# A change to a kernel

A Trainium2 kernel in raw Bass. Each change is traced through the code before it is run; then its result is given, and at the end why.

## The inputs

From the reference program:

~~~python
D_MODEL = 1024
BATCH = 1
SEQ = 256
DEPTH = 2
DEC_BATCH = 8
DEC_SEQ = 1
PAST_LEN = 1024
PAGE_SIZE = 128
PLE_DIM = 256
SSD_EXPAND = 2
SSD_D_INNER = SSD_EXPAND * D_MODEL
SSD_HEADDIM = 64
SSD_HEADS = SSD_D_INNER // SSD_HEADDIM
SSD_GROUPS = 4
SSD_HPG = SSD_HEADS // SSD_GROUPS
SSD_STATE = 128
SSD_CONV = 4
SSD_CHUNK = 128
SSD_CONV_DIM = SSD_D_INNER + 2 * SSD_GROUPS * SSD_STATE
SSD_IN_DIM = SSD_D_INNER + SSD_CONV_DIM + SSD_HEADS
NSA_HEADS = 16
NSA_KV_HEADS = 4
NSA_REP = NSA_HEADS // NSA_KV_HEADS
NSA_HEAD_DIM = D_MODEL // NSA_HEADS
NSA_BLOCK = 64
NSA_TOP_BLOCKS = 16
NSA_WINDOW = 512
NSA_QBLK = 16
NSA_KV_SLOTS = 4
NSA_IN_DIM = NSA_HEADS * NSA_HEAD_DIM + 6 * NSA_KV_HEADS * NSA_HEAD_DIM + 3 * NSA_HEADS
N_EXPERTS = 16
N_EXPERT_GROUPS = 4
EXPERTS_PER_GROUP = N_EXPERTS // N_EXPERT_GROUPS
MOE_TOP_K = 2
D_FF_EXPERT = 512
N_SSD_LAYERS = (DEPTH + 1) // 2
N_NSA_LAYERS = DEPTH // 2
DEEPNORM_ALPHA = (2.0 * DEPTH) ** 0.25
LN_EPS = 1e-5
~~~

The reference program's inputs, by name, type and shape:

~~~text
x_prompt: float32 [1, 256, 1024]
x_sample: float32 [8, 1, 1024]
state_ssm: float32 [1, 8, 32, 64, 128]
state_conv: float32 [1, 8, 3, 3072]
cache_kv: float32 [1, 80, 128, 4, 4, 64]
cache_win: float32 [1, 8, 512, 2, 4, 64]
page_table: int32 [8, 8]
p_prompt: float32 [2, 1, 256, 256]
p_sample: float32 [2, 8, 1, 256]
ssd_w_in: float32 [1, 1024, 5152]
ssd_conv_w: float32 [1, 4, 3072]
ssd_conv_b: float32 [1, 3072]
ssd_dt_bias: float32 [1, 32]
ssd_a_log: float32 [1, 32]
ssd_d: float32 [1, 32]
ssd_norm_g: float32 [1, 2048]
ssd_w_out: float32 [1, 2048, 1024]
nsa_w_in: float32 [1, 1024, 2608]
nsa_pos_w: float32 [1, 2, 64, 4]
nsa_w_out: float32 [1, 1024, 1024]
ln1_g: float32 [2, 1024]
ln1_b: float32 [2, 1024]
ln2_g: float32 [2, 1024]
ln2_b: float32 [2, 1024]
router_w: float32 [1024, 16]
router_bias: float32 [16]
moe_w_gate: float32 [2, 16, 1024, 512]
moe_w_up: float32 [2, 16, 1024, 512]
moe_w_down: float32 [2, 16, 512, 1024]
ple_proj: float32 [2, 256, 1024]
ple_gate: float32 [2, 1024, 1024]
~~~

## The kernel

This version passes the check below. Parts that the changes do not touch are left out, as marked.

~~~python
from contextlib import ExitStack
import numpy as np
import concourse.bass as bass
from concourse import mybir
F32 = mybir.dt.float32
I32 = mybir.dt.int32
ALU = mybir.AluOpType
ACT = mybir.ActivationFunctionType
AX = mybir.AxisListType
P = 128
D = 1024
KD = D // P
SEQ = 256
DB = 8
T = SEQ + DB
# ... lines 16 to 19 left out
JC = CD // P
AH, AKV, REP, BLK, WIN, PAST, PAGE = 16, 4, 4, 64, 512, 1024, 128
NPG = PAST // PAGE
NBP = PAST // BLK
QS = 64 ** -0.5
KVT = 6 * AKV * 64 // P
NE, FF, EG = 16, 512, 4
CH = 4096
# ... lines 28 to 30 left out
class Chain:
    def __init__(self, sem):
        self.sem, self.n = sem, 0
    def __call__(self, eng, ins):
        self.n += 1
        ins.then_inc(self.sem, 1)
        eng.wait_ge(self.sem, self.n)
def trunk(nc, I, O):
    root = ExitStack()
    with root:
        def sem(name):
            return root.enter_context(nc.semaphore(name))
        def keep(name, shape, dt=F32):
            return root.enter_context(nc.sbuf_tensor(name, shape, dt))
# ... lines 45 to 60 left out
        dve_step, act_step, pool_step = (Chain(sem(n)) for n in ("dve_step", "act_step", "pool_step"))
        ld_const, ld_u = sem("ld_const"), [sem(f"ld_unit{n}") for n in range(8)]
        ld_chunk = [sem("ld_chunk0"), sem("ld_chunk1")]
        chunk_count = [0, 0]
        stored = sem("stored")
        n_stored = [0]
        chunk = [ring[:, 1, c * CH:(c + 1) * CH] for c in range(3)]
        def load_chunk(sp, c, src):
            sp.dma_start(chunk[c][:, 0:src.shape[1]], src).then_inc(ld_chunk[c], 16)
        def store(eng, dst, src):
            n_stored[0] += 16
            eng.dma_start(dst, src).then_inc(stored, 16)
        proj_done, proj_taken = sem("proj_done"), sem("proj_taken")
        x_rows = [nc.dram_tensor(f"x_rows{L}", [T, D], F32, kind="Internal").ap() for L in range(2)]
        def load_unit(sp, L, n, dst):
            i, r = n // 6, n % 6
            src = I[("moe_w_gate", "moe_w_up", "moe_w_down")[r // 2]][NE * L + 2 * i + r % 2] if i < NE // 2 else I["ple_gate"][2 * L + r]
            sp.dma_start(dst, src).then_inc(ld_u[n % 8], 16)
        ld_cmp, c_used = [sem(f"ld_cmp{n}") for n in range(3)], sem("c_used")
        cmp_slot = lambda b: (b + 2) % 3
        cmp_buffer = lambda b: ring[:, 0, cmp_slot(b) * CH:(cmp_slot(b) + 1) * CH].rearrange("p (n c t) -> p n c t", n=NPG, c=4)
        def page_number(sp, i):
            return sp.value_load(ptab[0:1, i:i + 1], min_val=0, max_val=I["cmp_pages"].shape[0] - 1)
        def load_cmp(sp, b, page):
            for n in range(NPG):
                sp.dma_start(cmp_buffer(b)[:, n], I["cmp_pages"][bass.ds(page[b * NPG + n], 1)].rearrange("a p c t -> (a p) c t")).then_inc(ld_cmp[cmp_slot(b)], 16)
# ... lines 87 to 93 left out
            return 16 * (L * (7 if n % 8 < 2 else 6) + n // 8 + 1)
        ln_sems = [sem("ln_" + n) for n in ("mean", "cent", "sq", "var", "sqrt", "norm", "out")]
        router_sems = [sem("r_" + n) for n in ("log", "sig", "turn", "gate", "rank", "slots", "xtr", "xtok", "idx", "tok", "rows", "got", "over", "row0", "row1")]
# ... lines 97 to 102 stand in the diff
            return ssd_sems[-1]
        with ExitStack() as ssd:
            def sb(name, shape, dt=F32):
                return ssd.enter_context(nc.sbuf_tensor(name, shape, dt))
# ... lines 107 to 151 left out
            pt = [ssd.enter_context(nc.psum_tensor(f"ss{i}", [P, 512], F32)) for i in range(8)]
# ... lines 153 to 159 left out
            o_done, o_taken, d0, t0 = proj_done, proj_taken, JC + 1, 2 * JC + 1
            taken = lambda m: 2 * m + 1
            read_by = [min(NPC, 8 + 3 * (i + 1) // 2 if i < 8 else 20 + 2 * (i - 7)) for i in range(NPAIR)]
            new_by = [min(2 * i, 16) if i < 9 else 16 + i - 8 if i < 14 else 21 + 3 * (i - 13) for i in range(NPAIR)]
# ... lines 164 to 175 stand in the diff
            ld_b = [stage_sem(f"s_ld_b{n}") for n in range(2)]
            ld_c = [stage_sem(f"s_ld_c{n}") for n in range(2)]
            ld_w = [stage_sem(f"s_ld_w{n}") for n in range(8)]
# ... lines 179 to 183 left out
            with nc.Block() as block:
                @block.sync
                def _(sp):
                    def load_wk(c):
                        sp.dma_start(wk[c % 3], I["ssd_w_in"][wk_src[c]]).then_inc(ld_wk[c % 3], 16)
                    def load_state(b):
                        sp.dma_start(std[b % 4], I["state_ssm"][b].rearrange("(j p) n -> p j n", p=P)).then_inc(ld_sd[b % 4], 16)
                    def store_state(b):
                        sp.wait_ge(new_state, 4 * (b + 1))
                        sp.dma_start(O["ssm_sample"][b].rearrange("(j p) n -> p j n", p=P), std[b % 4]).then_inc(st_out[b % 4], 16)
# ... lines 194 to 201 left out
                    def load_w(n):
                        sp.dma_start(w_at[n], I["ssd_w_out"][n]).then_inc(ld_w[n], 16)
                    sp.dma_start(xT[:], I["xT"].rearrange("(k p) t -> p k t", p=P)).then_inc(ld_x, 16)
                    sp.dma_start(wdt.rearrange("p k n -> p (k n)"), I["ssd_w_dt"]).then_inc(ld_dt, 16)
                    load_wk(0)
                    for dst, name in ((convp, "conv_params"), (taps[:, :, 0:3, :], "conv_state"),
# ... lines 208 to 211 left out
                        sp.dma_start(dst, I[name]).then_inc(ld_const, 16)
                    sp.dma_start(wb[:], I["pos_w"]).then_inc(ld_pos, 16)
                    sp.dma_start(ptab[:], I["page_table"]).then_inc(ld_pos, 16)
                    load_wk(1)
                    load_wk(2)
                    sp.dma_start(hsel, I["hsel"]).then_inc(ld_hsel, 16)
# ... lines 218 to 227 left out
                    sp.dma_start(O["conv_prompt"], lastp[:]).then_inc(conv_out, 16)
                    sp.dma_start(O["conv_sample"], taps[:, :, 1:4, :]).then_inc(conv_out, 16)
# ... lines 230 to 260 left out
                    load_unit(sp, 0, 4, ring[:, 1, CH:2 * CH])
                    sp.wait_ge(st_taken, NG)
                    store(sp, O["ssm_prompt"].rearrange("(j p) n -> p j n", p=P), stp)
# ... lines 264 to 267 left out
                    load_unit(sp, 0, 5, ring[:, 1, 2 * CH:3 * CH])
                    for n, c in enumerate((1, 2, 0)):
                        sp.wait_ge(w_read, n + 1)
                        load_unit(sp, 0, c, ring[:, 0, c * CH:(c + 1) * CH])
# ... lines 272 to 278 stand in the diff
                    def to_end(g):
                        pool.wait_ge(y_done, 8 * g + 8)
                        if g == 0:
# ... lines 282 to 290 left out
                    def add_squares(g):
# ... lines 292 to 294 left out
                        G.tensor_tensor(s[:, 0], s[:, 0], s[:, 1], ALU.add).then_inc(sq_sum, 1)
# ... lines 296 to 306 left out
                    G.tensor_tensor(s[:, :, 0], s[:, :, 0], s[:, :, 1], ALU.add).then_inc(s_sum, 1)
# ... lines 308 to 312 left out
                def _(act):
# ... lines 314 to 317 left out
                    def take_z(j):
                        act.wait_ge(z_done, j + 1)
                        A(zs[:, j, :], z_bank[:, 0:T], ACT.Copy).then_inc(z_taken, 1)
# ... lines 321 to 333 left out
                    def root(g):
                        act.wait_ge(ms_done, g + 1)
                        A(rr[:, g, :], ms_bank[g][:, 0:T], ACT.Sqrt, scale=1.0 / 512, bias=epst[:, 0:1]).then_inc(sqrt_done, 1)
# ... lines 337 to 348 left out
                    for m in range(1, NT):
# ... lines 350 to 353 left out
                        A(raw[:, m % 2, 3:SEQ + 3], pt[m % 4][:, 0:SEQ], ACT.Copy).then_inc(tile_taken, 1)
                        A(taps[:, j, 3, :], pt[m % 4][:, SEQ:T], ACT.Copy).then_inc(tile_taken, 1)
# ... lines 356 to 396 left out
                    act.wait_ge(s_gated, 1)
# ... lines 398 to 401 left out
                    root(1)
                    for g in range(NG):
                        act.wait_ge(st_done, g + 1)
# ... lines 405 to 411 stand in the diff
                def _(pe):
                    tr, mm = nc.tensor.transpose, nc.tensor.matmul
# ... lines 414 to 499 left out
                    def mean_square(g):
                        pe.wait_ge(sq_sum, g + 1)
                        if g == 0:
                            pe.wait_ge(s_sum, 1)
# ... lines 504 to 507 left out
                        if g == 3:
                            pe.wait_ge(sqrt_done, 3)
                        mm(ms_bank[g][:, 0:T], ones[:], zs[:, 4 * g, :], start=True, stop=True).then_inc(ms_done, 1)
# ... lines 511 to 519 left out
                    def out_part(m, g):
                        if m == 0:
                            pe.wait_ge(y_ready, 4 * g + 4)
                        for k in range(4 * g, 4 * g + 4):
# ... lines 524 to 527 left out
                            if m == KD - 1 and k in (5, 9, 13):
                                last.then_inc(w_read, 1)
# ... lines 530 to 598 left out
                def _(dve):
# ... lines 600 to 735 left out
                    V.tensor_tensor(c3, c3, zs[:, :, SEQ:T], ALU.mult).then_inc(s_gated, 1)
                    y_out(JX - 1)
                    def normalize(g):
                        dve.wait_ge(sqrt_done, g + 1)
                        dve.wait_ge(sq_done, g + 1)
                        dve_step(dve, V.reciprocal(rr[:, g, :], rr[:, g, :]))
                        for j in range(4 * g, 4 * g + 4):
                            V.scalar_tensor_tensor(cv[:, j, :], cv[:, j, :], normg[:, j:j + 1], rr[:, g, :], ALU.mult, ALU.mult).then_inc(y_ready, 1)
                    dve.wait_ge(s_sum, 1)
# ... lines 745 to 755 left out
        class Norm:
            def __init__(self, L, which, src, sq, rs, pm, pv):
                self.src, self.sq, self.rs, self.pm, self.pv = src, sq, rs, pm, pv
                self.use = 2 * L + which
                self.g, self.b = lnp[:, L, 2 * which, :], lnp[:, L, 2 * which + 1, :]
            def pe(self, pe, ready=None):
                s_mean, s_cent, s_sq, s_var, s_sqrt, s_rs, s_out = ln_sems
                for k in range(KD):
                    if ready is not None:
                        ready(k)
                    last = nc.tensor.matmul(self.pm[:, 0:T], ones[:], self.src[:, k, :], start=k == 0, stop=k == KD - 1)
                last.then_inc(s_mean, 1)
                for k in range(KD):
# ... lines 769 to 781 stand in the diff
            def dve(self, dve):
                s_mean, s_cent, s_sq, s_var, s_sqrt, s_rs, s_out = ln_sems
                V = nc.vector
                dve.wait_ge(s_mean, self.use + 1)
                dve_step(dve, V.tensor_scalar(self.rs[:, 0, :], self.pm[:, 0:T], 1.0 / D, None, ALU.mult))
                for k in range(KD):
                    V.tensor_tensor(self.src[:, k, :], self.src[:, k, :], self.rs[:, 0, :], ALU.subtract).then_inc(s_cent, 1)
# ... lines 789 to 792 left out
                for k in range(KD):
                    V.tensor_tensor(self.src[:, k, :], self.src[:, k, :], self.rs[:, 0, :], ALU.mult).then_inc(s_rs, 1)
            def out_ready(self, eng, k):
                eng.wait_ge(ln_sems[-1], KD * self.use + k + 1)
        CAP = 64
        def tail(L, out=None):
            ld_p, e_done, e_sig, e_out, e_proj, e_pre = ple_sems
            r_log, r_sig, r_turn, r_gate, r_rank, r_slots, r_xtr, r_xtok, r_idx, r_tok, r_rows, r_got, r_over, r_row0, r_row1 = router_sems
            gathered, packed, gu_done, silu_ok, hid_ok, turned, ht_ok, down_done, ys_ok, sc_done, acc_ok = moe_sems
            tile3 = [(0, P), (P, P), (SEQ, DB)]
            NF, NP2 = FF // P, NE // 2
            n1, n2, n8 = NP2 * L, 2 * NP2 * L, 8 * NP2 * L
            with ExitStack() as st:
                def sb(name, shape, dt=F32):
                    return st.enter_context(nc.sbuf_tensor(f"{name}{L}", shape, dt))
                ple = sb("ple_projected", [P, KD, T])
# ... lines 809 to 811 left out
                gto = sb("gates_over", [NE, T])
# ... lines 813 to 824 left out
                sel1 = sb("slot_onehot", [P, 3, NE * CAP])
                idxf, idxi, gcol = sb("slot_token", [P, NP2]), sb("slot_token_int", [P, NP2], I32), sb("slot_gate", [P, NP2])
                pT = ring2[:, 0, 0:2 * T].rearrange("p (k t) -> p k t", k=2)
                wple = ring2[:, 0, 2 * T:2 * T + 2 * D].rearrange("p (k n) -> p k n", k=2)
                scT = sg[0:NE, 0:T]
                xtok = [xrow[:, 0, :], xrow[:, 1, :], ys[:]]
# ... lines 831 to 834 left out
                gb = [st.enter_context(nc.psum_tensor(f"mg{L}{n}", [P, 512], F32)) for n in range(2)]
                hb = [st.enter_context(nc.psum_tensor(f"mh{L}{n}", [P, 512], F32)) for n in range(2)]
                ob = [st.enter_context(nc.psum_tensor(f"mo{L}{n}", [P, 512], F32)) for n in range(4)]
                ln_a = Norm(L, 0, xT, acc, rs, gb[0], gb[1])
                ln_b = Norm(L, 1, acc, xT, rs, hb[0], hb[1])
                unit = lambda n: ring[:, (n % 8) // 3, ((n % 8) % 3) * CH:((n % 8) % 3 + 1) * CH] if n % 8 < 6 else ring2[:, n % 8 - 6, :]
                row = [r_row0, r_row1]
# ... lines 842 to 845 left out
                def overflow(eng, body, first=None, last=None):
                    n = eng.value_load(most[0:1, 0:1], min_val=0, max_val=T)
                    with eng.If(n > CAP):
                        if first is not None:
                            first()
                        with eng.Fori(0, NE) as e:
                            body(e)
                        if last is not None:
                            last()
                with nc.Block() as block:
                    @block.sync
                    def _(sp):
                        sp.dma_start(pT, I["pT"][L].rearrange("(k p) t -> p k t", p=P)).then_inc(ld_p, 16)
                        sp.dma_start(wple, I["ple_proj"][L].rearrange("p (k n) -> p k n", k=2)).then_inc(ld_p, 16)
# ... lines 860 to 868 stand in the diff
                                sp.wait_ge(gu_done, n2 + 2 * i + 1 + r // 2)
# ... lines 870 to 881 stand in the diff
                        if L == 0:
                            page = [page_number(sp, n) for n in range(2 * NPG)]
                            load_cmp(sp, 0, page)
                            sp.wait_ge(ln_sems[0], 2 * L + 2)
                            for c in range(2):
                                load_chunk(sp, c, I["nsa_w_in"][c])
                            sp.wait_ge(e_done, 4)
                            load_cmp(sp, 1, page)
                        if out is not None:
                            for m in range(0, KD, 2):
                                sp.wait_ge(e_out, KD * L + m + 2)
                                store(sp, out[:, m:m + 2, :], xT[:, m:m + 2, :])
                    @block.tensor
# ... lines 895 to 900 stand in the diff
                        last.then_inc(r_log, 1)
                        def turn_x(c):
# ... lines 903 to 919 stand in the diff
                        for q, (t0, n) in enumerate(tile3):
                            last = tr(hb[1][0:n, q * NE:(q + 1) * NE], scT[:, t0:t0 + n], ident[0:NE, 0:NE])
# ... lines 922 to 929 stand in the diff
                            for p in range(q):
                                mm(hb[0][0:n, q * NE:(q + 1) * NE], ones[:, 0:n], insel[:, p, :], start=p == 0, stop=False)
                            mm(hb[0][0:n, q * NE:(q + 1) * NE], tri[0:n, 0:n], insel[0:n, q, :], start=q == 0, stop=True)
                        for q, (t0, n) in enumerate(tile3):
                            last = mm(hb[0][:, 3 * NE:4 * NE], ones[0:n, :], insel[0:n, q, :], start=q == 0, stop=q == 2)
                        last.then_inc(r_rank, 1)
                        def slot_tokens(i, bank, at):
# ... lines 937 to 959 stand in the diff
                                for k in range(4):
                                    last = tr(gb[a][:, k * P:(k + 1) * P], xrow[:, i % 2, (4 * a + k) * P:(4 * a + k + 1) * P], ident[:])
                                last.then_inc(gathered, 1)
                        def landed(n):
# ... lines 964 to 975 stand in the diff
                                last.then_inc(gu_done, 1)
                        def turn(i):
# ... lines 978 to 980 left out
                            for f in range(NF):
                                last = tr(ob[0][:, f * P:(f + 1) * P], hid[:, f * P:(f + 1) * P], ident[:])
                            last.then_inc(turned, 1)
                        def down(i):
                            pe.wait_ge(ht_ok, n1 + i + 1)
                            if i >= 1:
                                pe.wait_ge(ys_ok, n2 + 2 * i)
                            for s in range(2):
                                landed(6 * i + 4 + s)
                            for a in range(2):
                                for k in range(NF):
                                    for s in range(2):
                                        o = k * D + a * 512
                                        last = mm(ob[2 + a][s * CAP:(s + 1) * CAP, :], ht[:, k, s * CAP:(s + 1) * CAP], unit(6 * i + 4 + s)[:, o:o + 512],
                                                  start=k == 0, stop=k == NF - 1)
                            last.then_inc(down_done, 1)
# ... lines 997 to 1014 stand in the diff
                            down(i)
                            if i == 0:
                                turn_rows(1)
                        scatter(NP2 - 1)
                        def over_experts(e):
                            pe.wait_ge(o_dve, NDV * e + 2)
                            mm(gb[0][:, 0:T], ones[0:NE, :], gox, start=True, stop=True).then_inc(o_pe, 1)
# ... lines 1022 to 1037 left out
                        pe.wait_ge(r_over, 2 * L + 2)
                        ln_b.pe(pe)
                        for m in range(KD):
                            n = 6 * NP2 + m // 4
# ... lines 1042 to 1045 left out
                            wc = unit(n).rearrange("p (k n) -> p k n", k=KD)
                            for k in range(KD):
                                if m == 0:
                                    ln_b.out_ready(pe, k)
                                last = mm(gb[m % 2][:, 0:T], wc[:, k, (m % 4) * P:(m % 4 + 1) * P], acc[:, k, :], start=k == 0, stop=k == KD - 1)
                            last.then_inc(e_done, 1)
# ... lines 1052 to 1058 stand in the diff
                            t0, n = tile3[c // 2]
                            act.wait_ge(r_xtr, 6 * L + c + 1)
                            A_(xtok[c // 2][0:n, (c % 2) * 512:(c % 2 + 1) * 512], xtr_bank[c][0:n, :], ACT.Copy).then_inc(r_xtok, 1)
# ... lines 1062 to 1070 stand in the diff
                                if i >= 1:
                                    act.wait_ge(gu_done, n2 + 2 * i)
                                A_(xg[:, 4 * a:4 * a + 4, :].rearrange("p k c -> p (k c)"), gb[a][:], ACT.Copy).then_inc(packed, 1)
                        pack(0)
                        for i in range(NP2):
                            act.wait_ge(gu_done, n2 + 2 * i + 1)
                            if i >= 1:
                                act.wait_ge(hid_ok, n1 + i)
                            A_(sg[:], hb[0][:], ACT.Silu).then_inc(silu_ok, 1)
                            if i == 0:
                                act.wait_ge(r_got, L + 1)
                                A_(gto[:], ob[2][0:NE, 0:T], ACT.Copy)
# ... lines 1083 to 1085 left out
                            A_(ht[:].rearrange("p f c -> p (f c)"), ob[0][:], ACT.Copy).then_inc(ht_ok, 1)
# ... lines 1087 to 1093 left out
                            for a in range(2):
                                A_(ys[:, a * 512:(a + 1) * 512], ob[2 + a][:], ACT.Copy).then_inc(ys_ok, 1)
                            if i == 0:
                                pack(1)
                        def over_silu(e):
                            for f in range(NF):
                                act.wait_ge(o_pe, NPE * e + f + 2)
                                A_(osg, hb[0][:, 0:T], ACT.Silu).then_inc(o_act, 1)
                        overflow(act, over_silu)
                        ln_b.act(act)
                        for m in range(KD):
                            act.wait_ge(e_done, KD * L + m + 1)
                            if m >= 2:
                                act.wait_ge(e_out, KD * L + m - 1)
# ... lines 1108 to 1119 stand in the diff
                    def _(dve):
                        V = nc.vector
                        V.memset(sel[:], 0.5)
                        V.memset(score[:], 0.5)
                        V.tensor_copy(route[:, :, 0:1], tokid[:].unsqueeze(2))
                        ln_a.dve(dve)
                        dve.wait_ge(r_turn, L + 1)
                        V.tensor_tensor(sel[:, 0:2, :], hb[1][:, 0:2 * NE].rearrange("p (q e) -> p q e", q=2), rbias[:].unsqueeze(1).to_broadcast([P, 2, NE]), ALU.add)
                        dve_step(dve, V.tensor_tensor(sel[0:DB, 2, :], hb[1][0:DB, 2 * NE:3 * NE], rbias[0:DB, :], ALU.add))
# ... lines 1129 to 1133 left out
                        i1 = V.tensor_tensor(e4, si, sj, ALU.is_equal)
                        V.tensor_copy(score[:, 0:2, :], hb[1][:, 0:2 * NE].rearrange("p (q e) -> p q e", q=2))
# ... lines 1136 to 1152 left out
                        V.tensor_tensor(i3, i3, best[:].rearrange("p q g -> p (q g)").unsqueeze(2).to_broadcast([P, 3 * EG, EG]), ALU.mult).then_inc(r_gate, 1)
                        dve.wait_ge(r_gate, 2 * L + 1)
# ... lines 1155 to 1157 left out
                        gates = route[:, :, 1:1 + NE]
                        V.tensor_tensor(gates, rank[:], wsum[:].unsqueeze(2).to_broadcast([P, 3, NE]), ALU.mult).then_inc(r_gate, 1)
                        dve.wait_ge(r_rank, L + 1)
                        for q0, q1, n in ((0, 2, P), (2, 3, DB)):
                            pk = hb[0][0:n, q0 * NE:q1 * NE].rearrange("p (q e) -> p q e", e=NE)
                            i1 = V.tensor_tensor(slot[0:n, q0:q1, :], pk, insel[0:n, q0:q1, :], ALU.mult)
                        dve_step(dve, i1)
                        def onehot(e0, e1):
                            for q0, q1, n in ((0, 2, P), (2, 3, DB)):
                                V.tensor_tensor(sel1[0:n, q0:q1, e0 * CAP:e1 * CAP].rearrange("p q (e c) -> p q e c", c=CAP),
                                                slot[0:n, q0:q1, e0:e1].unsqueeze(3).to_broadcast([n, q1 - q0, e1 - e0, CAP]),
                                                iota64[0:n, :].unsqueeze(1).unsqueeze(1).to_broadcast([n, q1 - q0, e1 - e0, CAP]), ALU.is_equal).then_inc(r_slots, 1)
                        def slot_gates(i, n, bank):
# ... lines 1171 to 1179 stand in the diff
                            pk = hb[0][0:n, q0 * NE:q1 * NE].rearrange("p (q e) -> p q e", e=NE)
# ... lines 1181 to 1188 stand in the diff
                        onehot(2, NE)
                        dve_step(dve, V.tensor_scalar(acc[:], xT[:], ALPHA, None, ALU.mult))
                        def scatter_gates(i):
                            return V.tensor_scalar(sgt[:, i, :], iotaT[:], idxf[:, i:i + 1], gcol[:, i:i + 1], ALU.is_equal, ALU.mult)
# ... lines 1193 to 1198 left out
                        for i in range(NP2):
                            dve.wait_ge(silu_ok, n1 + i + 1)
                            dve.wait_ge(gu_done, n2 + 2 * i + 2)
                            if i >= 1:
                                dve.wait_ge(turned, n1 + i)
                            V.tensor_tensor(hid[:], hb[1][:], sg[:], ALU.mult).then_inc(hid_ok, 1)
# ... lines 1205 to 1212 stand in the diff
                        add(NP2 - 1)
                        def zero_row():
                            V.memset(gox, 0.0).then_inc(o_dve, 1)
                        def over_add(e):
                            dve.wait_ge(o_dve, NDV * e + 1)
                            V.tensor_scalar(gox, gto[:], ident[0:NE, bass.ds(e, 1)], None, ALU.mult).then_inc(o_dve, 1)
                            for f in range(NF):
# ... lines 1220 to 1222 left out
                                V.tensor_tensor(ohid[:, f, :], gb[0][:, 0:T], ohu, ALU.mult).then_inc(o_dve, 1)
                            for d in range(KD):
                                dve.wait_ge(o_pe, NPE * e + NF + d + 2)
                                V.tensor_tensor(acc[:, d, :], acc[:, d, :], ob[0][:, 0:T], ALU.add).then_inc(o_dve, 1)
                        dve.wait_ge(acc_ok, n8 + 8 * NP2)
                        overflow(dve, over_add, zero_row, lambda: dve.wait_ge(o_dve, 1 + NDV * NE))
                        V.memset(cmax[:], 0.0).then_inc(r_over, 1)
                        ln_b.dve(dve)
                        for m in range(KD):
# ... lines 1232 to 1234 left out
                            if L == 0 and m < 4:
                                if m == 0:
                                    dve.wait_ge(ld_cmp[cmp_slot(0)], 16 * NPG)
                                i1 = cmp_multiply(V, 0, m)
                                if m == 3:
                                    dve_step(dve, i1)
                            elif L == 0:
                                i1 = cmp_sum(V, 0, m - 4)
                                if m == 7:
                                    i1.then_inc(c_used, 1)
        tail(0)
        with ExitStack() as nsa:
            def sb(name, shape, dt=F32):
                return nsa.enter_context(nc.sbuf_tensor(name, shape, dt))
# ... lines 1249 to 1289 left out
            tile_done, tile_taken, d0, t0 = proj_done, proj_taken, JC + 1 + KD, 2 * JC + 1 + KD
# ... lines 1291 to 1295 left out
            c_mult = sem("c_mult")
            ld_kv, kv_used, q_zero, q_ok, ld_nc = [sem(f"d_ldkv{n}") for n in range(5)], sem("d_kv_used"), sem("d_q_zero"), sem("d_q_ok"), sem("n_ld")
            o_dec, ld_wo = sem("d_o_dec"), [sem("n_ld_wo0"), sem("n_ld_wo1")]
            kc_ok, pre_tr, vtok_ok, gtok_ok, vnew_ok, csc, cexp_in, cexp, pc_ok, pc_tr, pct_ok = (
                sem("h_" + n) for n in ("kc", "pre_tr", "vtok", "gtok", "vnew", "csc", "cexp_in", "cexp", "pc", "pc_tr", "pct"))
            score_done, soft_done, ex_done, wgt_ok, scaled, tr_ok, pts_ok, pv_ok, ot_ok = (
                sem("u_" + n) for n in ("score", "soft", "exp", "wgt", "scaled", "tr", "pts", "pv", "ot"))
            k18_ok, gl_ok, s_small, s_half, imp_in, imp_ok, imp_read, win_read, to_exp, exped, p_ok, t_ok, t_taken, o_head, o_turned = (
                sem("d_" + n) for n in ("k18", "gl", "s_small", "s_half", "imp_in", "imp", "imp_read", "win_read", "to_exp", "exped", "p", "t", "tk",
                                        "o_head", "o_turned"))
            NU = 4 * KD
            def unit(u):
                i, v, half = u // 4, (u // 2) % 2, u % 2
                return i, 64 * half, v, 8 * (i // 4) + i % 4 + 4 * half, 2 * (i // 4) + half
            def load_kv(sp, j, page):
                s = KV_SLOT[j]
                for g in range(4):
                    if j < 4:
                        b, table, first = 2 * g + j % 2, "ksel_pages", 4 * (j // 2)
                    elif j < 6:
                        sp.dma_start(kv_buf[s][:, g * 1024:(g + 1) * 1024].rearrange("p (c t) -> p c t", c=2), I["kwin"][2 * g + j - 4]).then_inc(ld_kv[s], 16)
                        continue
                    elif (j - 6) % 3 == 2:
                        sp.dma_start(kv_buf[s][:, g * 1024:(g + 1) * 1024].rearrange("p (a c) -> p a c", a=4), I["vwin"][2 * g + (j - 6) // 3]).then_inc(ld_kv[s], 16)
# ... lines 1320 to 1322 left out
                    for q in range(4):
                        src = I[table][bass.ds(page[b * NPG + first + q], 1)].rearrange("a p c -> (a p) c")
                        sp.dma_start(kv_buf[s][:, (4 * g + q) * 256:(4 * g + q + 1) * 256], src).then_inc(ld_kv[s], 16)
            with nc.Block() as block:
                @block.sync
                def _(sp):
# ... lines 1329 to 1337 left out
                    for dst, n in ((dm, "dist_masked"), (cbias, "cmp_bias"), (cmask, "cmp_mask"), (biasd, "bias_dec"), (biasw, "bias_win"), (cbd, "bias_cmp"),
                                   (g4, "same_group"), (idx, "block_idx"), (mb, "batch_mask"), (gmask, "gate_mask"), (gsel, "gate_sel")):
                        sp.dma_start(dst[:], I[n]).then_inc(ld_nc, 16)
# ... lines 1341 to 1388 left out
                def _(pe):
# ... lines 1390 to 1420 left out
                    def values(pair):
                        i, v = pair // 2, pair % 2
                        ob = pt[4 + i % 2]
# ... lines 1424 to 1601 left out
                def _(act):
                    A_ = nc.scalar.activation
# ... lines 1604 to 1669 left out
                def _(dve):
# ... lines 1671 to 1681 left out
                    i1 = V.memset(vx[:], 0.0)
# ... lines 1683 to 1687 left out
                    for p in range(2):
                        for half in range(2):
                            r = slice(64 * half, 64 * half + 64)
                            i1 = V.tensor_copy(qbd[r, p, :].rearrange("q (b c) -> q b c", c=144)[:, :, 8 * p + 4 * half:8 * p + 4 * half + 4],
# ... lines 1692 to 1694 left out
                    for a in range(4):
                        i1 = V.tensor_tensor(ctmp[:, a, :].rearrange("p (n l) -> p n l", l=BLK), kvT[:, a, 0:SEQ].rearrange("p (n l) -> p n l", l=BLK),
# ... lines 1697 to 1700 left out
                    for p in range(2):
                        for half in range(2):
                            r, base = slice(64 * half, 64 * half + 64), 288 * p + 16 * half
                            V.tensor_copy(kcx[r, p, half, :], kc[r, p, :])
                            i1 = V.tensor_copy(vx[r, base:base + 272].rearrange("q (r c) -> q r c", c=68)[:, :, 0:4],
# ... lines 1706 to 1790 left out
                    for u in range(NU):
# ... lines 1792 to 1803 left out
                        if u == 1:
                            dve.wait_ge(pc_tr, 1)
                            V.tensor_copy(pct[:], pt[5][0:64, 0:SEQ]).then_inc(pct_ok, 1)
                            for p in range(2):
                                V.tensor_copy(k18[:, p, :, 0:1], kvT[:, K_SEL + p, SEQ:T].unsqueeze(2))
                                V.tensor_copy(k18[:, p, :, 1:2], kvT[:, K_WIN + p, SEQ:T].unsqueeze(2))
                                i1 = V.tensor_copy(k18[:, p, :, 2:2 + NBP], kcd[:, p, :, :])
                            i1.then_inc(k18_ok, 1)
# ... lines 1812 to 1834 left out
                    for p in range(2):
                        for half in range(2):
                            for t in range(2):
                                r, h0 = slice(64 * half, 64 * half + 64), 8 * p + 4 * half
                                i1 = V.tensor_copy(oT[r, 4 * p:4 * p + 4, SEQ:T].rearrange("q r (g t) -> q t g r", t=2)[:, t],
                                              dp[1][r, (2 * t + p) * P:(2 * t + p + 1) * P].rearrange("q (g x h) -> q x g h", x=2, h=AH)[:, t, :, h0:h0 + 4])
                    i1.then_inc(o_dec, 1)
# ... lines 1842 to 1846 left out
            chunk_count[1] += nchunk // 2
        tail(1, out=O["y"])
        with nc.Block() as block:
# ... lines 1850 to 1855 stand in the diff
    c["ident"] = np.eye(P, dtype=np.float32)
    c["ones"] = np.ones((P, P), np.float32)
    tri = (r[:, None] <= r[None, :]).astype(np.float32)
# ... lines 1859 to 1884 left out
def kernel(x_prompt, x_sample, state_ssm, state_conv, cache_kv, cache_win, page_table, p_prompt, p_sample,
# ... lines 1886 to 1934 left out
    I = {n: nc.dram_tensor("in_" + n, a.shape, mybir.dt.from_np(a.dtype), kind="ExternalInput").ap() for n, a in ins.items()}
    O = {n: nc.dram_tensor("out_" + n, s, F32, kind="ExternalOutput").ap() for n, s in outs.items()}
# ... lines 1937 to 1949 left out
~~~

## The check

Each version is built for the chip and then run in the instruction-level simulator with its race detector on. The run must end, and the outputs must be finite and agree with the reference within bounds. A version can fail by a data race, a semaphore race, a deadlock, NaN or inf, wrong values, a read of memory that it has not written, or a refusal by the build. The simulator fills memory that was never written with NaN and refuses most reads of bytes that still belong to an earlier tile.

## Change 1, to the kernel above

~~~diff
--- before.py
+++ after.py
@@ -97,6 +97,7 @@
         ple_sems = [sem("e_" + n) for n in ("ld", "done", "sig", "out", "proj", "pre")]
         moe_sems = [sem("m_" + n) for n in ("gather", "packed", "gate_up", "silu", "hid", "turned", "ht", "down", "ys", "scatter", "acc")]
         over_sems = [[sem(f"over{L}_{n}") for n in ("ld", "dve", "pe", "act")] for L in range(2)]
+        win_out = sem("win_out")
         ssd_sems = []
         def stage_sem(name):
             ssd_sems.append(nc.alloc_semaphore(name=name))
@@ -164,12 +165,12 @@
             (ld_x, ld_dt, ld_pos, ld_hsel, pos_d, pos_a, pads, dt_abs, dt_ready, da_ready, conv_done, silu_done, conv_out,
              tr_done, tr_taken, cum_pe, cum_ready, exp_pe, ex_ready, bc_pe, bc_rows_out, yd_ready, cb_done, cb_ready, bc_done, seg_done, exp_done, w_done,
              y_done, y_taken, xe_ready, st_done, st_taken, dec_read, new_state, sd_scaled, z_done, z_taken, z_silu, y_gated, sq_done, s_sq,
-             sq_sum, s_sum, s_gated, ms_done, sqrt_done, y_ready, w_read, win_out) = (
+             sq_sum, s_sum, s_gated, ms_done, sqrt_done, y_ready, w_read) = (
                 stage_sem("s_" + n) for n in (
                     "ld_x", "ld_dt", "ld_pos", "ld_hsel", "pos_d", "pos_a", "pads", "dt_abs", "dt_ready", "da_ready", "conv_done", "silu_done", "conv_out",
                     "tr_done", "tr_taken", "cum_pe", "cum_ready", "exp_pe", "ex_ready", "bc_pe", "bc_rows_out", "yd_ready", "cb_done", "cb_ready", "bc_done", "seg_done", "exp_done", "w_done",
                     "y_done", "y_taken", "xe_ready", "st_done", "st_taken", "dec_read", "new_state", "sd_scaled", "z_done", "z_taken", "z_silu", "y_gated", "sq_done", "sample_sq",
-                    "sq_sum", "sample_sum", "sample_gated", "ms_done", "sqrt_done", "y_ready", "w_read", "win_out"))
+                    "sq_sum", "sample_sum", "sample_gated", "ms_done", "sqrt_done", "y_ready", "w_read"))
             ld_wk = [stage_sem(f"s_ld_wk{c}") for c in range(3)]
             st_out = [stage_sem(f"s_out{n}") for n in range(4)]
             ld_sd = [stage_sem(f"s_ld_sd{n}") for n in range(4)]
@@ -272,7 +273,6 @@
                     sp.wait_ge(o_done, d0 + KD)
                     load_unit(sp, 0, 3, ring[:, 1, 0:CH])
                     sp.wait_ge(conv_out, 32)
-                    sp.wait_ge(win_out, 16)
                 @block.gpsimd
                 def _(pool):
                     G = nc.gpsimd
@@ -405,7 +405,6 @@
                         A(stp[:, 4 * g:4 * g + 4, :], st_bank[g][:].rearrange("p (j n) -> p j n", j=4), ACT.Copy).then_inc(st_taken, 1)
                         if g == 1:
                             root(2)
-                    act.dma_start(O["win_old"], I["cache_win"][:, 1:, :]).then_inc(win_out, 16)
                     square(3)
                     root(3)
                 @block.tensor
@@ -769,13 +768,15 @@
                     pe.wait_ge(s_sq, KD * self.use + k + 1)
                     last = nc.tensor.matmul(self.pv[:, 0:T], ones[:], self.sq[:, k, :], start=k == 0, stop=k == KD - 1)
                 last.then_inc(s_var, 1)
-            def act(self, act):
+            def act(self, act, between=None):
                 s_mean, s_cent, s_sq, s_var, s_sqrt, s_rs, s_out = ln_sems
                 for k in range(KD):
                     act.wait_ge(s_cent, KD * self.use + k + 1)
                     nc.scalar.activation(self.sq[:, k, :], self.src[:, k, :], ACT.Square).then_inc(s_sq, 1)
                 act.wait_ge(s_var, self.use + 1)
                 nc.scalar.activation(self.rs[:, 1, :], self.pv[:, 0:T], ACT.Sqrt, scale=1.0 / D, bias=epst[:, 0:1]).then_inc(s_sqrt, 1)
+                if between is not None:
+                    between()
                 for k in range(KD):
                     act.wait_ge(s_rs, KD * self.use + k + 1)
                     nc.scalar.activation(self.src[:, k, :], self.src[:, k, :], ACT.Identity, scale=self.g[:, k:k + 1], bias=self.b[:, k:k + 1]).then_inc(s_out, 1)
@@ -860,9 +861,9 @@
                         if L == 1:
                             for n in range(3, 6):
                                 load_unit(sp, L, n, unit(n))
+                        load_unit(sp, L, 7, unit(7))
                         sp.wait_ge(e_proj, KD * (L + 1))
-                        for n in range(6, 8):
-                            load_unit(sp, L, n, unit(n))
+                        load_unit(sp, L, 6, unit(6))
                         for n in range(8, 6 * NP2 + 2):
                             i, r = (n - 8) // 6, (n - 8) % 6
                             if r < 4:
@@ -870,12 +871,14 @@
                             else:
                                 sp.wait_ge(down_done, n1 + i + 1)
                             load_unit(sp, L, n, unit(n))
+                        if L == 1:
+                            sp.dma_start(O["win_old"], I["cache_win"][:, 1:, :]).then_inc(win_out, 16)
                         def over_load(e):
                             sp.wait_ge(o_dve, NDV * e + 1)
                             for w, name in enumerate(("moe_w_gate", "moe_w_up", "moe_w_down")):
                                 src = I[name][bass.ds(NE * L + e, 1)].rearrange("a p n -> (a p) n")
                                 sp.dma_start(ring[:, 1, w * CH:(w + 1) * CH], src).then_inc(o_ld, 16)
-                        sp.wait_ge(r_over, L + 1)
+                        sp.wait_ge(r_over, 2 * L + 1)
                         sp.wait_ge(gu_done, n2 + 2 * NP2)
                         sp.wait_ge(down_done, n1 + NP2)
                         overflow(sp, over_load)
@@ -895,6 +898,16 @@
                     def _(pe):
                         tr, mm = nc.tensor.transpose, nc.tensor.matmul
                         ln_a.pe(pe)
+                        def project(m):
+                            if m == 0:
+                                pe.wait_ge(ld_p, 32 * L + 32)
+                            if m >= 4:
+                                pe.wait_ge(e_pre, KD * L + m - 1)
+                            for k in range(2):
+                                last = mm(ob[m if m < 4 else 2 + m % 2][:, 0:T], wple[:, k, m * P:(m + 1) * P], pT[:, k, :], start=k == 0, stop=k == 1)
+                            last.then_inc(e_proj, 1)
+                        for m in range(4):
+                            project(m)
                         for k in range(KD):
                             ln_a.out_ready(pe, k)
                             last = mm(hb[0][0:NE, 0:T], rw[:, k, :], xT[:, k, :], start=k == 0, stop=k == KD - 1)
@@ -903,17 +916,11 @@
                             t0, n = tile3[c // 2]
                             if c >= 4:
                                 pe.wait_ge(r_xtok, 6 * L + c - 3)
+                            elif c >= 2:
+                                pe.wait_ge(e_pre, KD * L + c - 1)
                             for a in range(4):
                                 last = tr(xtr_bank[c][0:n, a * P:(a + 1) * P], xT[:, 4 * (c % 2) + a, t0:t0 + n], ident[:])
                             last.then_inc(r_xtr, 1)
-                        def project(m):
-                            if m == 0:
-                                pe.wait_ge(ld_p, 32 * L + 32)
-                            if m >= 2:
-                                pe.wait_ge(e_pre, KD * L + m - 1)
-                            for k in range(2):
-                                last = mm(ob[2 + m % 2][:, 0:T], wple[:, k, m * P:(m + 1) * P], pT[:, k, :], start=k == 0, stop=k == 1)
-                            last.then_inc(e_proj, 1)
                         turn_x(0)
                         turn_x(1)
                         pe.wait_ge(r_sig, L + 1)
@@ -922,8 +929,8 @@
                         last.then_inc(r_turn, 1)
                         for c in range(2, 6):
                             turn_x(c)
-                        project(0)
-                        project(1)
+                        project(4)
+                        project(5)
                         pe.wait_ge(r_gate, 2 * L + 1)
                         tri = m384[:, 0:P]
                         for q, (t0, n) in enumerate(tile3):
@@ -937,23 +944,24 @@
                             for q, (t0, n) in enumerate(tile3):
                                 last = mm(bank[:, at:at + 1 + NE], sel1[0:n, q, i * P:(i + 1) * P], route[0:n, q, :], start=q == 0, stop=q == 2)
                             return last
-                        pe.wait_ge(r_gate, 2 * L + 2)
+                        project(6)
+                        project(7)
                         pe.wait_ge(r_slots, 4 * L + 2)
-                        pe.wait_ge(r_xtok, 6 * L + 4)
-                        slot_tokens(0, ob[0], 0).then_inc(r_idx, 1)
-                        for m in range(2, KD):
-                            project(m)
-                        def other_slots():
-                            pe.wait_ge(r_slots, 4 * L + 4)
-                            for i in range(1, NP2):
-                                last = slot_tokens(i, ob[1], (i - 1) * (1 + NE))
-                            last.then_inc(r_idx, 1)
-                            pe.wait_ge(r_over, L + 1)
+                        pe.wait_ge(r_xtok, 6 * L + 6)
+                        for a in range(2):
+                            for k in range(4):
+                                d = 4 * a + k
+                                for q, (t0, n) in enumerate(tile3):
+                                    last = mm(gb[a][:, k * P:(k + 1) * P], xtok[q][0:n, d * P:(d + 1) * P], sel1[0:n, q, 0:P], start=q == 0, stop=q == 2)
+                            last.then_inc(gathered, 1)
+                        def gates_over():
+                            pe.wait_ge(e_pre, KD * (L + 1))
+                            pe.wait_ge(r_over, 2 * L + 1)
                             for q, (t0, n) in enumerate(tile3):
                                 last = tr(ob[2][0:NE, t0:t0 + n], gover[0:n, q, :], ident[0:n, 0:n])
                             last.then_inc(r_got, 1)
                         def turn_rows(i):
-                            pe.wait_ge(row[i % 2], 16 * (4 * L + i // 2 + 1))
+                            pe.wait_ge(row[i % 2], 16 * (4 * L + i // 2 + 1 if i % 2 else 3 * L + i // 2))
                             for a in range(2):
                                 if i >= 2:
                                     pe.wait_ge(acc_ok, n8 + 8 * (i - 2) + 6 + 2 * a)
@@ -964,12 +972,21 @@
                             pe.wait_ge(ld_u[n % 8], unit_value(L, n))
                         def gate_up(i):
                             pe.wait_ge(packed, n2 + 2 * i + 2)
+                            if i == 0:
+                                pe.wait_ge(r_over, 2 * L + 1)
                             if i >= 1:
                                 pe.wait_ge(hid_ok, n1 + i)
                             for w in range(2):
                                 for s in range(2):
                                     landed(6 * i + 2 * w + s)
                                 for k in range(KD):
+                                    if i == 0 and w == 1:
+                                        if k == 0:
+                                            pe.wait_ge(r_gate, 2 * L + 2)
+                                            pe.wait_ge(r_slots, 4 * L + 4)
+                                        slots = slot_tokens(k, ob[1], k * (1 + NE))
+                                        if k == KD - 1:
+                                            slots.then_inc(r_idx, 1)
                                     for s in range(2):
                                         last = mm(hb[w][s * CAP:(s + 1) * CAP, :], xg[:, k, s * CAP:(s + 1) * CAP],
                                                   unit(6 * i + 2 * w + s)[:, k * FF:(k + 1) * FF], start=k == 0, stop=k == KD - 1)
@@ -997,18 +1014,17 @@
                         def scatter(i):
                             pe.wait_ge(ys_ok, n2 + 2 * i + 2)
                             if i == 0:
-                                pe.wait_ge(r_tok, 3 * L + 3)
+                                pe.wait_ge(r_tok, 2 * L + 2)
                             for d in range(KD):
                                 if 8 * i + d >= 4:
                                     pe.wait_ge(acc_ok, n8 + 8 * i + d - 3)
                                 mm(sc_bank[d % 4][:, 0:T], ys[:, d * P:(d + 1) * P], sgt[:, i, :], start=True, stop=True).then_inc(sc_done, 1)
-                        turn_rows(0)
                         for i in range(NP2):
                             gate_up(i)
                             if i >= 1:
                                 scatter(i - 1)
                             else:
-                                other_slots()
+                                gates_over()
                             turn(i)
                             if 1 <= i < NP2 - 1:
                                 turn_rows(i + 1)
@@ -1052,7 +1068,13 @@
                     @block.scalar
                     def _(act):
                         A_ = nc.scalar.activation
-                        ln_a.act(act)
+                        def take_projected(m):
+                            act.wait_ge(e_proj, KD * L + m + 1)
+                            A_(ple[:, m, :], ob[m if m < 4 else 2 + m % 2][:, 0:T], ACT.Copy).then_inc(e_pre, 1)
+                        def first_projected():
+                            for m in range(4):
+                                take_projected(m)
+                        ln_a.act(act, first_projected)
                         act.wait_ge(r_log, L + 1)
                         A_(scT, hb[0][0:NE, 0:T], ACT.Sigmoid).then_inc(r_sig, 1)
                         for c in range(6):
@@ -1062,9 +1084,8 @@
                             if c % 2 == 1:
                                 act.wait_ge(r_xtok, 6 * L + c + 1)
                                 act.dma_start(x_rows[L][t0:t0 + n, :], xtok[c // 2][0:n, :]).then_inc(r_rows, 16)
-                        for m in range(KD):
-                            act.wait_ge(e_proj, KD * L + m + 1)
-                            A_(ple[:, m, :], ob[2 + m % 2][:, 0:T], ACT.Copy).then_inc(e_pre, 1)
+                        for m in range(4, KD):
+                            take_projected(m)
                         def pack(i):
                             for a in range(2):
                                 act.wait_ge(gathered, n2 + 2 * i + a + 1)
@@ -1108,12 +1129,11 @@
                             A_(sgm[:, m % 2, :], gb[m % 2][:, 0:T], ACT.Sigmoid).then_inc(e_sig, 1)
                     @block.gpsimd
                     def _(pool):
-                        for i in range(NP2):
-                            pool.wait_ge(r_tok, 3 * L + (1 if i == 0 else 2))
-                            if i == 0:
+                        for i in range(1, NP2):
+                            pool.wait_ge(r_tok, 2 * L + 1)
+                            if i == 1:
                                 pool.wait_ge(r_rows, 48 * (L + 1))
-                            if i >= 2:
-                                pool.wait_ge(gathered, n2 + 2 * i - 2)
+                            pool.wait_ge(gathered, n2 + max(2, 2 * i - 2))
                             nc.gpsimd.indirect_dma_start(xrow[:, i % 2, :], None, x_rows[L][:, :],
                                                          bass.IndirectOffsetOnAxis(idxi[:, i:i + 1], 0)).then_inc(row[i % 2], 16)
                     @block.vector
@@ -1171,9 +1191,8 @@
                             V.tensor_copy(idxi[:, i:i + n], bank[:, 0:17 * n].rearrange("p (i c) -> p i c", c=17)[:, :, 0]).then_inc(r_tok, 1)
                             V.tensor_copy(idxf[:, i:i + n], bank[:, 0:17 * n].rearrange("p (i c) -> p i c", c=17)[:, :, 0])
                             for h in range(2):
-                                r, c = slice(64 * h, 64 * h + 64), 1 + 2 * i + h
-                                src = bank[r, c:c + 1] if n == 1 else bank[r, 3:3 + 19 * n].rearrange("p (i c) -> p i c", c=19)[:, :, h]
-                                i1 = V.tensor_copy(gcol[r, i:i + n], src)
+                                r = slice(64 * h, 64 * h + 64)
+                                i1 = V.tensor_copy(gcol[r, i:i + n], bank[r, 1:1 + 19 * n].rearrange("p (i c) -> p i c", c=19)[:, :, h])
                             dve_step(dve, i1)
                         onehot(0, 2)
                         for q0, q1, n in ((0, 2, P), (2, 3, DB)):
@@ -1181,8 +1200,6 @@
                             i1 = V.tensor_scalar(gover[0:n, q0:q1, :], pk, CAP + 0.5, None, ALU.is_gt)
                         dve_step(dve, V.tensor_reduce(cmax[:], hb[0][0:1, 3 * NE:4 * NE], AX.X, ALU.max))
                         V.tensor_copy(most[:], cmax[:])
-                        dve.wait_ge(r_idx, 2 * L + 1)
-                        slot_gates(0, 1, ob[0])
                         dve.wait_ge(r_gate, 2 * L + 2)
                         V.tensor_tensor(gover[:, 0:2, :], gover[:, 0:2, :], gates[:, 0:2, :], ALU.mult)
                         V.tensor_tensor(gover[0:DB, 2, :], gover[0:DB, 2, :], gates[0:DB, 2, :], ALU.mult).then_inc(r_over, 1)
@@ -1205,8 +1222,8 @@
                             if i >= 1:
                                 add(i - 1)
                             else:
-                                dve.wait_ge(r_idx, 2 * L + 2)
-                                slot_gates(1, NP2 - 1, ob[1])
+                                dve.wait_ge(r_idx, L + 1)
+                                slot_gates(0, NP2, ob[1])
                                 for j in range(NP2):
                                     i1 = scatter_gates(j)
                                 i1.then_inc(r_tok, 1)
@@ -1850,6 +1867,7 @@
             @block.sync
             def _(sp):
                 sp.wait_ge(stored, n_stored[0])
+                sp.wait_ge(win_out, 16)
 def consts():
     c = {}
     r = np.arange(P)
~~~

### Trace

1. The diff, in order.
   - `win_out` moves from the stage semaphores to the root.
   - The SSD stage loses `sp.wait_ge(win_out, 16)` and the ACT-queue `win_old` copy.
   - `Norm.act` gains a `between` callback after its Sqrt.
   - SP loads unit 7 before `e_proj`, copies `win_old` at L=1, and waits `r_over` 2L+1.
   - PE: `project(0..3)` goes to `ob[0..3]` early and 4..7 later. Pair 0 is gathered by matmul into `gb`. Slot tokens for all pairs go to `ob[1]` inside `gate_up(0)`. `gates_over` and new `row` and `r_tok` values follow.
   - ACT: projections 0..3 are taken inside `ln_a.act`.
   - Pool: gathers start at i=1.
   - DVE: one `slot_gates(0, NP2, ob[1])`.
   - The end block waits `win_out`.

2. `win_out`: one increment of 16, at L=1, and one wait of 16 in the final block. The SSD stage no longer names it, and its tuple and name list both lose one entry. Moving it to the root adds one live semaphore to later stages. The printed lines do not give the total against the 256 the Trainium skill states ("Trainium Architecture"), so no overflow is shown.

3. Unit 7: does it overwrite `wple` or `pT`? `unit(7)` is `ring2[:, 1]`. `pT` and `wple` take 528 + 2048 = 2576 elements of `ring2[:, 0]`, which is unit 6, and that load still waits `e_proj` KD(L+1). Slot 7 keeps its order of loads, so `unit_value` holds.

4. Early projections. `project(0)` waits `ld_p` 32L+32 from two loads at the top of SP. For m=0..3 the banks are distinct. m=4 waits `e_pre` 8L+3, the take of m=2 from `ob[2]`; m=5 waits 8L+4 for `ob[3]`; m=7 waits 8L+6, the take of m=5. ACT uses the same bank expression.
   Deadlock? ACT takes 0..3 after its Sqrt, which needs only `ln_a.pe`, already issued. Take 4 follows six `r_xtok` copies, whose transposes PE issues before `project(4)`. `project(6)` needs take 4, which needs nothing later. This closes.

5. `turn_x`: c=2 waits `e_pre` 8L+1 and c=3 waits 8L+2, freeing `ob[0]` and `ob[1]` if those are `xtr_bank[2]` and `[3]`. The definition of `xtr_bank` is left out. The later `c >= 4` waits on `r_xtok` c-3 fit banks repeating every four, and the old code wrote `ob[2]`/`ob[3]` in projections without waiting for `r_xtok`, so those two are not among them.

6. Matmul gather of pair 0. Output `gb[a][:, k*P:]` is 128 features by 128 slots, with contraction over 128, 128 and 8 tokens. `sel1[..., 0:P]` comes from `onehot(0, 2)`, two increments, so `r_slots` 4L+2 is right. All of `xtok` is written at `r_xtok` 6L+6, which also frees the last transposed banks. Each 128-column group finishes its three matmuls before the next `start`; that start clears bits, not data ("PSUM"). Empty slots become zero rows, giving zero hidden values. `gathered` rises by 2, as the removed `turn_rows(0)` did, and `pack(0)` sees n2+1 and n2+2.

7. `gate_up(0)`: `hb[0]` still holds ranks read by DVE. The wait `r_over` 2L+1 follows the `gover` and `cmax` reads. Counts: `r_over` has two increments per L, so 1 then 3. The same value suits SP, and `most` precedes that increment on DVE.
   At w=1, k=0 it waits `r_gate` 2L+2 and `r_slots` 4L+4, then k=0..7 write columns 17k, up to 136, of `ob[1]`. `KD` equals `NP2`, 8. The open `hb[1]` group lies in another bank. `r_idx` becomes L+1.

8. `slot_gates(0, 8, ob[1])`: the gate of expert 2i+h lies at 17i + 1 + 2i + h = 1 + 19i + h. For i=0 that is 1+h, for i=3 it is 58+h, for i=7 it is 134+h, inside 136. The slice 1:153 stays in the bank and only columns h are picked. `r_tok` is 2 per L: Pool waits 2L+1 and `scatter(0)` waits 2L+2, which also puts the `ob[1]` reads first.

9. Rows. `row[1]` serves 1, 3, 5, 7: 4L + i//2 + 1. `row[0]` serves 2, 4, 6: 3L + i//2, so at L=1 it is 4, 5, 6. Pool i=1 waits `gathered` n2+2, after PE read `xrow`, and `r_rows` 48(L+1). i=2 rewrites `xrow[:, 0]` with the same two facts known. i=3 waits n2+4, after `turn_rows(1)`.

10. `gates_over`: `e_pre` 8(L+1) frees `ob[2]` from m=6. ACT copies `gto` after `r_got` and before `ht_ok`, which `down(0)` awaits before rewriting `ob[2]`.

11. Removed chain: `turn_rows(0)` waited on `row[0]`, whose DMA waited on `r_rows`. Does something depend on it? `xtok[2]` is `ys`, and its rows 0:8 are read by the store to `x_rows`. ACT writes `ys` at i=0 after `down(0)`. PE's reads of it are closed by `gathered`, then `packed`. For the DMA's read, the printed lines leave only Pool's wait, which reaches PE at `turn_rows(1)`, after `down(0)`. ACT's waits before the `ys` copies are the left-out lines 1087 to 1093, which surely hold the `down_done` wait, `pack(i + 1)` and a `sc_done` wait, with room for a further one. This point stays open; the printed lines neither show the wait nor exclude it.

12. DVE without the early `slot_gates(0, ...)`: `most` loses a following chain step, but the `r_over` increment is on a later instruction of the same FIFO engine. `gover` is ready before its multiply because `dve_step` on the later reduce comes first.

13. Weighing. All counts, banks and columns agree. The riskiest access is the ACT write of `ys` against the `x_rows` store, a possible data race if the left-out lines carry no `r_rows` wait. No printed line gives a certain fault. The forecast is a pass, with that race as the main alternative; the `gathered`, `r_xtok` and `r_over` waits close the new gather.

Verdict before the run: it passes the check (chance of passing: 60 in 100).

### Result

The version passed the check. It also gave the right result on a Trainium2 chip.

## Why change 1 passed

A near version failed with a data race:

~~~text
PsumBankConflict: PSUM bank conflict (core 0): PE WRITE(mh00) and the earlier DVE READ(mh00) both use PSUM bank 2, partitions 0-31, and nothing orders them: the earlier instruction is DVE instruction #770 and engine PE is only synchronized with DVE instructions through #767.
Prior Instruction I-4596 : DVE TensorReduce out=[dt.float32@cmax0_set:[[1, 1], [1, 1]]] in=[dt.float32@mh00_set+48:[[512, 1], [1, 16]]] op=AluOpType.max axis=AxisListType.X  update:S[dve_step]++1
[cut]
~~~

From that version to this one:

~~~diff
--- before.py
+++ after.py
@@ -879,5 +879,5 @@
                                 src = I[name][bass.ds(NE * L + e, 1)].rearrange("a p n -> (a p) n")
                                 sp.dma_start(ring[:, 1, w * CH:(w + 1) * CH], src).then_inc(o_ld, 16)
-                        sp.wait_ge(r_over, L + 1)
+                        sp.wait_ge(r_over, 2 * L + 1)
                         sp.wait_ge(gu_done, n2 + 2 * NP2)
                         sp.wait_ge(down_done, n1 + NP2)
@@ -957,5 +957,5 @@
                         def gates_over():
                             pe.wait_ge(e_pre, KD * (L + 1))
-                            pe.wait_ge(r_over, L + 1)
+                            pe.wait_ge(r_over, 2 * L + 1)
                             for q, (t0, n) in enumerate(tile3):
                                 last = tr(ob[2][0:NE, t0:t0 + n], gover[0:n, q, :], ident[0:n, 0:n])
@@ -973,4 +973,6 @@
                         def gate_up(i):
                             pe.wait_ge(packed, n2 + 2 * i + 2)
+                            if i == 0:
+                                pe.wait_ge(r_over, 2 * L + 1)
                             if i >= 1:
                                 pe.wait_ge(hid_ok, n1 + i)
~~~

The easiest place to break is `hb[0]`. DVE reads the ranks there for `slot`, `gover` and `cmax`, and `gate_up(0)` then overwrites that bank. In the old kernel PE reached `gate_up(0)` through `turn_rows(0)`. Its row came from a gather that waited on `r_tok`, which `slot_gates(0, 1, ob[0])` raised on DVE after the `cmax` reduce.

The change removes that chain. `packed` now rests on `gathered`, and the last DVE fact PE waits for there is `r_slots` 4L+2, from `onehot(0, 2)`. Two `gover` instructions and the reduce follow it. This matches the message: PE synchronized through #767, and the unordered read is #770, `op=AluOpType.max` on `mh00`.

The line that closes it is `pe.wait_ge(r_over, 2 * L + 1)` under `if i == 0`, because that increment follows the reduce in DVE program order. `gates_over` waits on `r_over` too, but only after `gate_up(0)`.

The rule is that two engines may not touch one PSUM bank and quadrant unordered. It comes from the message and from the Trainium skill's "PSUM" page, which calls a collision a hardware error. The message names layer 0, where L+1 and 2L+1 both equal 1, so the changed counts alone would not have removed it.

The trace in hindsight. Step 7 decided it: it saw that `hb[0]` still holds ranks, and that the new `r_over` wait follows the `gover` and `cmax` reads.

Step 11 asked what hung on the removed `turn_rows(0)` chain and followed only the `ys` store. It did not say that the chain had also guarded `hb[0]`. Step 13 likewise ranked the `ys` write as the riskiest access.

Step 11 rested on left-out lines, with "which surely hold the `down_done` wait" as a guess. Step 5 inferred the banks from an unprinted `xtr_bank`, and step 2 left the semaphore total open. The pass shows that the race detector found no race on `ys` or those banks, and that the build accepted the semaphore total. The chip run gave the right result, which does not prove the `ys` order.

To carry over. When a change replaces a DMA gather by matmuls and drops its waits, list every bank that the dropped chain had also released, and check that the next PE write to each still waits for the last DVE read. Where a semaphore rises twice per layer, check that its target scales as 2L.
